# A change to a kernel

A Trainium2 kernel in raw Bass. Each change is traced through the code before it is run; then its result is given, and at the end why.

## The inputs

From the reference program:

~~~python
D_MODEL = 1024
BATCH = 1
SEQ = 256
DEPTH = 1
GRID_W = 64
CTX_LEN = 256
N_DA_HEADS = 4
DA_HEAD_DIM = 64
DA_V_DIM = 2 * DA_HEAD_DIM
QK_WIDTH = N_DA_HEADS * 2 * DA_HEAD_DIM
ATTN_WIDTH = N_DA_HEADS * DA_V_DIM
N_FOURIER_GROUPS = 4
FOURIER_GROUP_DIM = 128
FOURIER_WIDTH = N_FOURIER_GROUPS * FOURIER_GROUP_DIM
MIX_WIDTH = ATTN_WIDTH + FOURIER_WIDTH
IN_PROJ_WIDTH = 2 * QK_WIDTH + ATTN_WIDTH + FOURIER_WIDTH
ROPE_THETA = 10000.0
ROPE_AXIS_DIM = DA_HEAD_DIM // 2
Q_BLOCK = 128
N_GROUPS = 4
EXPERTS_PER_GROUP = 8
N_EXPERTS = N_GROUPS * EXPERTS_PER_GROUP
TOP_K = 2
D_EXPERT = 512
MOE_BLOCK = 128
N_MOD = 6
EPS = 1e-6
DEPTH_2 = 2
N_MIXERS = 4
D_FF = 2816
REL_BUCKETS = 32
REL_MAX_DIST = 2048
REL_HEADS = 8
A_HEADS = 8
A_HEAD_DIM = D_MODEL // A_HEADS
IDX_HEADS = 8
IDX_DIM = 64
TOPK_MAX = 256
A_SPLITS = (D_MODEL, 2 * D_MODEL, 3 * D_MODEL,
            3 * D_MODEL + IDX_HEADS * IDX_DIM,
            3 * D_MODEL + IDX_HEADS * IDX_DIM + IDX_DIM)
def setup_inputs(seed=0):
    out = dict(first_inputs(seed))
    for name, value in second_inputs(seed + 1).items():
        if name != "x":
            out[name + "_2"] = value
    return out
def setup_inputs(seed=0):
    import zlib
    import numpy as np
    out = dict(_drawn_inputs(seed))
    spreads = {}
    factors = {'g_mix_norm': 2.755,
     'lambda_q1': 3.524,
     'lambda_k1': 5.768,
     'g_subln': 3.322,
     'b_router_group': 5.204,
     'b_router_expert': 5.559,
     'b_b_in_2': 3.993,
     'b_ln_g_2': 3.439,
     'b_ln_b_2': 8.0,
     'g_ffn_norm': 3.057,
     'b_b_sp_2': 3.297}
    for name, (base, spread) in spreads.items():
        noise = np.random.default_rng([zlib.crc32(name.encode()), seed]).standard_normal(out[name].shape)
        drawn = base * np.exp(spread * noise) if base else spread * noise
        out[name] = __import__('jax').numpy.asarray(drawn.astype(out[name].dtype))
    for name, factor in factors.items():
        out[name] = (out[name] * factor).astype(out[name].dtype)
    return out
~~~

## The kernel

This version passes the check below. Parts that the changes do not touch are left out, as marked.

~~~python
import math
from contextlib import ExitStack
import numpy as np
import concourse.bass as bass
from concourse import mybir
ALU = mybir.AluOpType
ACT = mybir.ActivationFunctionType
F32 = mybir.dt.float32
F32R = mybir.dt.float32r
AX_X = mybir.AxisListType.X
P = 128
D = 1024
KT = D // P
T = 256
# ... lines 15 to 17 left out
UW = 256
# ... lines 19 to 21 left out
HEADS1, HD1 = 4, 64
NE, DE = 32, 512
SLOTS = 64
NP = NE // 2
EX_RING = 12
EX_UNIT = 2048
TAKES = SLOTS
FF = 2816
FFC = FF // UW
HEADS2 = 8
TOPK = 64
BH = 3072
BT = BH // P
BGROUPS = 8
LAMBDA_INIT = 0.8 - 0.6 * math.exp(-0.3 * 0)
FAR = -1.0e38
TAKEN = -3.0e38
ADA_GROUPS = 4
CONSTS = {}
_at = 0
# ... lines 42 to 48 stand in the diff
FIRST = CONSTS["ones"][1]
U_ADA1 = 0
U_IN = U_ADA1 + 8
U_ADA2 = U_IN + 8
U_OUT = U_ADA2 + 16
U_MOE = U_OUT + 4
U_F = [U_MOE]
U_A = U_F[0] + 3 * FFC
U_AOUT = U_A + 15
U_F.append(U_AOUT + 4)
U_F.append(U_F[1] + 3 * FFC)
U_B = U_F[2] + 3 * FFC
U_BOUT = U_B + 24
U_F.append(U_BOUT + 12)
C_F = [i * FFC for i in range(4)]
C_H = [0, FFC, 2 * FFC, 3 * FFC + 12]
C_HB = 3 * FFC
LOOP = 4
N_UNITS = U_F[3] + 3 * FFC
def gate_unit(u0, ch):
# ... lines 69 to 77 left out
def constants():
    c = np.zeros((P, NCONST), np.float64)
    def put(name, a):
        lo, _ = CONSTS[name]
        c[:a.shape[0], lo:lo + a.shape[1]] = a
    p = np.arange(P)
    put("ident", np.eye(P))
    put("ones", np.ones((P, P)))
    put("flip", np.eye(P)[::-1])
    rot = np.zeros((P, P))
# ... lines 88 to 92 left out
    put("rot", rot)
    tok = np.arange(T)
    inv = (np.float32(10000.0) ** (-np.arange(0, 32, 2, dtype=np.float32) / np.float32(32))).astype(np.float32)
    pos = np.stack([tok // 64, tok % 64]).astype(np.float32)
    ang = (pos[(p % 64) // 32] * inv[(p % 32) % 16][:, None]).astype(np.float32)
    put("cos", np.cos(ang.astype(np.float64)))
    put("sin", np.sin(ang.astype(np.float64)))
    n = np.outer(tok, tok) % T
    cn, sn = np.cos(2 * np.pi * n / T), np.sin(2 * np.pi * n / T)
    for t in range(TT):
        lo = CONSTS["dft_cos"][0] + t * T
        c[:, lo:lo + T] = cn[t * P:(t + 1) * P]
        lo = CONSTS["dft_sin"][0] + t * T
        c[:, lo:lo + T] = sn[t * P:(t + 1) * P]
    m = np.outer(p, p) % P
    put("dft_ccos", np.cos(2 * np.pi * m / P) / math.sqrt(T * P))
    put("dft_csin", -np.sin(2 * np.pi * m / P) / math.sqrt(T * P))
    for t in range(TT):
        lo = CONSTS["causal"][0] + t * T
        c[:, lo:lo + T] = np.where(tok[None, :] <= (t * P + p)[:, None], 0.0, FAR)
    dist = np.maximum(T - 1 - np.arange(512), 0)
    large = 16 + (np.log(np.maximum(dist, 1).astype(np.float32) / np.float32(16)) / np.float32(math.log(2048 / 16))
                  * np.float32(16)).astype(np.int32)
    bucket = np.where(dist < 16, dist, np.minimum(large, 31))
    put("buckets", (np.arange(32)[:, None] == bucket[None, :]).astype(np.float64))
    sel = np.zeros((P, 8))
    for g in range(ADA_GROUPS):
        sel[32 * g, 2 * g] = sel[32 * g + 1, 2 * g + 1] = 1.0
    put("sel", sel)
# ... lines 122 to 127 stand in the diff
          w_router_expert, b_router_expert, w_gate, w_up, w_down, g_final, norm_g_2, final_g_2,
          ffn_w_in_2, ffn_w_out_2, rel_table_2, a_w_in_2, a_w_out_2, b_w_in_2, b_b_in_2, b_ln_g_2,
          b_ln_b_2, b_w_sp_2, b_b_sp_2, b_w_out_2, consts, out):
    stack = ExitStack()
    with stack:
        def sb(name, shape, dt=F32):
            return stack.enter_context(nc.sbuf_tensor(name, shape, dt))
        def sem(name):
            return stack.enter_context(nc.semaphore(name))
        ring = sb("ring", [P, RING, KT * UW])
        xT = sb("xT", [P, KT, T])
        scr = sb("scr", [P, KT * T])
        hT = scr[:, :].rearrange("p (k t) -> p k t", k=KT)
        split_at = nc.sbuf_base
        w_hi, w_lo = sb("w_hi", [P, SPLIT, KT * UW], F32R), sb("w_lo", [P, SPLIT, KT * UW], F32R)
        h_at = nc.sbuf_base
        h_hi, h_lo = sb("h_hi", [P, KT, T], F32R), sb("h_lo", [P, KT, T], F32R)
        hid_at = nc.sbuf_base
        hid_hi, hid_lo = sb("hid_hi", [P, 2, 2, T], F32R), sb("hid_lo", [P, 2, 2, T], F32R)
        gated_at = nc.sbuf_base
        gated = sb("gated", [P, 6 * 512])
# ... lines 149 to 154 stand in the diff
        acc = stack.enter_context(nc.psum_tensor("acc", [P, KT, T], F32))
        wk = stack.enter_context(nc.psum_tensor("wk", [P, 4, 512], F32))
        accf = acc[:, :, :].rearrange("p k t -> p (k t)")
        def const(name):
            lo, hi = CONSTS[name]
            return con[:, lo:hi]
        sel = const("sel")
        ident, ones, rot, flip = const("ident"), const("ones"), const("rot"), const("flip")
        cosT, sinT = const("cos"), const("sin")
        dft_cos = const("dft_cos").rearrange("p (t n) -> p t n", t=TT)
        dft_sin = const("dft_sin").rearrange("p (t n) -> p t n", t=TT)
        dft_ccos, dft_csin = const("dft_ccos"), const("dft_csin")
        causal = const("causal").rearrange("p (t n) -> p t n", t=TT)
        buckets = const("buckets")
        groups = const("groups")
        before, slots = const("before"), const("slots")
        used = [0]
        def area(n, at=None):
            if at is None:
# ... lines 174 to 176 left out
            return arena[:, at:at + n]
# ... lines 178 to 211 left out
        std = sb("std", [P, T + TT])
# ... lines 213 to 218 left out
        dve_step, act_step = sem("dve_step"), sem("act_step")
# ... lines 220 to 230 left out
        sq_ready, ss_ready, std_ready = sem("sq_ready"), sem("ss_ready"), sem("std_ready")
# ... lines 232 to 241 left out
        sc_ps, max_ready, exp_ready, attn_ready = (sem("sc_ps"), sem("max_ready"), sem("exp_ready"),
                                                   sem("attn_ready"))
        at_ps, at_ready, pv_ps, pv_ready = sem("at_ps"), sem("at_ready"), sem("pv_ps"), sem("pv_ready")
        sub_sq, sub_ss, sub_std, sub_done = sem("sub_sq"), sem("sub_ss"), sem("sub_std"), sem("sub_done")
        resid_ready, bank_whole = sem("resid_ready"), sem("bank_whole")
        rt_ps, rt_sb, rt_max, rt_exp, rt_g = sem("rt_ps"), sem("rt_sb"), sem("rt_max"), sem("rt_exp"), sem("rt_g")
        gt_ps, gt_sb, gt_out, gates_in = sem("gt_ps"), sem("gt_sb"), sem("gt_out"), sem("gates_in")
        silu_ready, hidden_ready, tail_in = sem("silu_ready"), sem("hidden_ready"), sem("tail_in")
        h2_ps, h2_ready, rank_ps, rank_ready = sem("h2_ps"), sem("h2_ready"), sem("rank_ps"), sem("rank_ready")
        ex_in = [sem(f"ex_in{j}") for j in range(EX_RING)]
        ex_done, pick_ready = sem("ex_done"), sem("pick_ready")
        xg_ps, xg_ready = sem("xg_ps"), sem("xg_ready")
        ex_silu, ex_hidden, turned_ps, turned_ready = (sem("ex_silu"), sem("ex_hidden"), sem("turned_ps"),
                                                       sem("turned_ready"))
        y0_ps, y_ready = sem("y0_ps"), sem("y_ready")
        spread_ps, spread_ready, spread_done = sem("spread_ps"), sem("spread_ready"), sem("spread_done")
        fb_in, fb_up, fb_silu, fb_mul, fb_hidden, fb_down = (sem("fb_in"), sem("fb_up"), sem("fb_silu"),
                                                             sem("fb_mul"), sem("fb_hidden"), sem("fb_down"))
        bias_in = sem("bias_in")
        rel_used, mask_ready = sem("rel_used"), sem("mask_ready")
# ... lines 262 to 267 stand in the diff
        ln_mean, ln_var, ln_std, ln_ready = sem("ln_mean"), sem("ln_var"), sem("ln_std"), sem("ln_ready")
        first_closed = sem("first_closed")
        sp_ps, sp_done = sem("sp_ps"), sem("sp_done")
        fin_ps, fin_sb, out_done = sem("fin_ps"), sem("fin_sb"), sem("out_done")
        reldist_dram = nc.dram_tensor("reldist_dram", (HEADS2, 512), F32, kind="Internal").ap()
        gates_dram = nc.dram_tensor("gates_dram", (NE, T), F32, kind="Internal").ap()
        base1 = area(8192)
        x_rows, c_rows = base1[:, 0:2048], base1[:, 2048:4096]
        cT = base1[:, 4096:6144].rearrange("p (k t) -> p k t", k=KT)
        hcT = base1[:, 6144:8192].rearrange("p (k t) -> p k t", k=KT)
        x_rows = x_rows.rearrange("p (a d) -> p a d", a=TT)
        c_rows = c_rows.rearrange("p (a d) -> p a d", a=TT)
        prob = base1[:, 0:2048].rearrange("p (b m k) -> p b m k", b=2, m=2)
        attn = base1[:, 2048:3072].rearrange("p (b k) -> p b k", b=2)
        attnT = base1[:, 3072:5120].rearrange("p (b k t) -> p b k t", b=2, k=4)
        heads_o = base1[:, 5120:6144].rearrange("p (h t) -> p h t", h=4)
        dft_sb = base1[:, 6144:8192].rearrange("p (g a n) -> p g a n", g=4, a=2)
        mixT = area(2048).rearrange("p (k t) -> p k t", k=KT)
        raw = mixT
        qT = area(1024).rearrange("p (k t) -> p k t", k=4)
# ... lines 288 to 294 left out
        gates = arena[:, 0:NE * T].rearrange("p (e t) -> p e t", e=NE)
        lg = arena[:, 8192:8264].rearrange("p (t n) -> p t n", t=2)
        rt = arena[:, 8264:8264 + 512]
        gT = arena[:, 8800:9056]
        fb_w = arena[:, 11648:17792].rearrange("p (w n) -> p w n", w=3)
# ... lines 300 to 311 left out
        def ex_slot(j):
# ... lines 313 to 317 left out
            return arena[:, at:at + EX_UNIT]
# ... lines 319 to 324 left out
        flag = stack.enter_context(nc.sbuf_tensor("flag", [P, 1], mybir.dt.int32))
        used[0] = 0
        qA = area(2048).rearrange("p (k t) -> p k t", k=8)
        kA = area(2048).rearrange("p (k t) -> p k t", k=8)
        vA = area(2048).rearrange("p (k f) -> p k f", k=2)
        qiA = area(1024).rearrange("p (k t) -> p k t", k=4)
        kiA = area(256)
        wiA = area(16).rearrange("p (t h) -> p t h", t=2)
        bias = area(3072).rearrange("p (h j) -> p h j", h=8)
        score = area(512).rearrange("p (t k) -> p t k", t=2)
        amask = area(512).rearrange("p (t k) -> p t k", t=2)
        relb = area(1024).rearrange("p (b k) -> p b k", b=2)
        lgA = area(1024).rearrange("p (b t k) -> p b t k", b=2, t=2)
        prA = area(1024).rearrange("p (b t k) -> p b t k", b=2, t=2)
        ptA = area(1024).rearrange("p (b k t) -> p b k t", b=2, k=2)
        mixA = area(2048).rearrange("p (k t) -> p k t", k=8)
        top8 = area(16).rearrange("p (t k) -> p t k", t=2)
        stA = area(64)
        used[0] = 0
        uB = area(6144).rearrange("p (k t) -> p k t", k=BT)
        vB = area(6144).rearrange("p (t f) -> p t f", t=2)
        wspT = area(1024).rearrange("p (g t) -> p g t", g=8)
# ... lines 347 to 353 stand in the diff
        sil = gated[:, 0:1024].rearrange("p (b m t) -> p b m t", b=2, m=2)
        hid = gated[:, 1024:2048].rearrange("p (b m t) -> p b m t", b=2, m=2)
        spb = scr[:, 0:512].rearrange("p (j t k) -> p j t k", j=2, t=2)
        ropea = scr[:, 0:1024].rearrange("p (b k t) -> p b k t", b=2, k=2)
        ropeb = scr[:, 1024:2048].rearrange("p (b k t) -> p b k t", b=2, k=2)
        stdh, rstdh = gated[:, 0:1024], gated[:, 1024:2048]
        nmax, nbias, sums, rsum = (sm(16).rearrange("p (s m) -> p s m", m=2) for _ in range(4))
        reltab = sb("reltab", [32, HEADS2])
        reldist = gated[0:HEADS2, 0:512]
        rstd_ctx, std_ctx = gated[:, 1024:1024 + T], gated[:, 1280:1280 + T]
        mod_rows = gated[:, 2048:2560]
        rows2d = lambda v: v.rearrange("(r q) -> r q", q=P)
        ROWS = [(rows1[0:48, :], rows2d(b_ada[0])), (rows1[48:56, :], rows2d(g_mix_norm[0])),
                (rows1[56:64, :], rows2d(g_ffn_norm[0])), (rows1[64:72, :], rows2d(g_final)),
                (rows1[72:120, :], norm_g_2.rearrange("l n (r q) -> (l n r) q", q=P)),
                (rows1[120:128, :], rows2d(final_g_2)),
                (rows2[0:24, :], rows2d(b_b_in_2[0, 0:BH])), (rows2[24:48, :], rows2d(b_ln_g_2[0])),
                (rows2[48:72, :], rows2d(b_ln_b_2[0])), (rows2[72:73, :], g_subln),
                (rows3[0:1, :], lambda_q1), (rows3[1:2, :], lambda_q2),
# ... lines 373 to 382 left out
        ada_v = w_ada[0].rearrange("(k p) (b f) -> b k p f", p=P, f=KT * UW)
        in_v = w_in[0].rearrange("(k p) (u f) -> u p k f", p=P, f=UW)
        out_v = w_out[0].rearrange("(k p) (u f) -> u p k f", p=P, f=UW)
        gate_v = w_gate[0].rearrange("e (k p) (u f) -> u e p k f", p=P, f=UW)
        up_v = w_up[0].rearrange("e (k p) (u f) -> u e p k f", p=P, f=UW)
# ... lines 388 to 391 left out
        ffin_v = [ffn_w_in_2[i // 2, i % 2].rearrange("(k p) (u f) -> u p k f", p=P, f=UW) for i in range(4)]
        ffout_v = [ffn_w_out_2[i // 2, i % 2].rearrange("(u k p) f -> u p k f", p=P, k=2) for i in range(4)]
        aout_v = a_w_out_2[0].rearrange("(k p) (u f) -> u p k f", p=P, f=UW)
        ain_v = a_w_in_2[0].rearrange("(k p) f -> p k f", p=P)
        bin_v = b_w_in_2[0].rearrange("(k p) (u f) -> u p k f", p=P, f=UW)
        bout_v = b_w_out_2[0].rearrange("(u k p) f -> u p k f", p=P, k=2)
        A_UNITS = [3072, 3328, 3584] + [UW * u for u in range(12)]
        def slot_cols(u, w=UW):
# ... lines 400 to 402 left out
        fin = arena[:, 0:2048]
        sq2 = arena[:, 0:2048]
        std3, rstd3 = arena[:, 2048:2048 + T], arena[:, 2560:2560 + T]
        mix_hi = nc.alloc_sbuf_tensor_at("mix_hi", [P, KT, T], F32R, offset=gated_at)
        mix_lo = nc.alloc_sbuf_tensor_at("mix_lo", [P, KT, T], F32R, offset=hid_at)
        u_scaled_sb = nc.alloc_sbuf_tensor_at("u_scaled_sb", [P, 2, 2, T], F32, offset=hid_at)
        def halves(hi, v, w=UW, rows=False):
# ... lines 410 to 415 left out
        def split_high(v, i=None):
            if v >= split_of(N_UNITS):
                return
            u, n = unit_of(v), KT * (136 if v == TAIL else UW)
# ... lines 420 to 425 left out
            nc.scalar.activation(w_hi[:, v % SPLIT, 0:n], ring[:, u % RING, 0:n], ACT.Copy).then_inc(w_hi_ready, 1)
        def split_low(v, i=None, eng=nc.vector):
            if v >= split_of(N_UNITS):
                return
            u, n = unit_of(v), KT * (136 if v == TAIL else UW)
# ... lines 431 to 435 left out
        block = stack.enter_context(nc.Block())
# ... lines 437 to 447 left out
        def _(sp):
# ... lines 449 to 528 left out
            for a, lo in enumerate(A_UNITS):
# ... lines 530 to 535 left out
                else:
                    fetch(u, slot_cols(u), ain_v[:, :, lo:lo + UW])
# ... lines 538 to 554 left out
        def _(pe):
# ... lines 556 to 592 left out
            def first_rows3(dst, v, fresh):
                wh, wl = halves(w_hi, v), halves(w_lo, v)
                for t in range(TT):
                    r = slice(t * P, (t + 1) * P)
                    for k in range(KT):
                        if t == 0:
                            pe.wait_ge(h_hi_ready, fresh + k + 1)
                        mm(dst[:, t * UW:(t + 1) * UW], h_hi[:, k, r], wh[:, k, :], start=t == 0 and k == 0, stop=False,
                           skip_group_check=True)
                        mm(dst[:, t * UW:(t + 1) * UW], h_hi[:, k, r], wl[:, k, :], start=False, stop=False,
                           skip_group_check=True)
                for t in range(TT):
                    r = slice(t * P, (t + 1) * P)
                    for k in range(KT):
                        if t == 0:
                            pe.wait_ge(h_lo_ready, fresh + k + 1)
                        last = mm(dst[:, t * UW:(t + 1) * UW], h_lo[:, k, r], wh[:, k, :], start=False, stop=False,
                                  skip_group_check=True)
                return last
            def project_rows3(dst, v, close_row=None, closes=True):
                wh, wl = halves(w_hi, v), halves(w_lo, v)
                for t in range(TT):
                    r = slice(t * P, (t + 1) * P)
                    for k in range(KT):
                        last = triple(dst[:, t * UW:(t + 1) * UW], (h_hi[:, k, r], h_lo[:, k, r]),
# ... lines 618 to 627 left out
            def project_rows(dst, w, src):
                for t in range(TT):
                    for k in range(KT):
                        last = mm(dst[:, t * UW:(t + 1) * UW], src[:, k, t * P:(t + 1) * P], w[:, k, :],
# ... lines 632 to 699 left out
            pe.wait_ge(std_ready, 1)
# ... lines 701 to 730 left out
            for r in range(4):
                pe.wait_ge(grp_out, r + 1)
                if r == 0:
                    pe.wait_ge(std_ready, 2)
# ... lines 735 to 845 left out
            mm(wk[:, 3, 0:NE], before, chosen[0], start=True, stop=True)
            mm(wk[:, 3, NE:2 * NE], ones, chosen[0], start=True, stop=False)
            mm(wk[:, 3, NE:2 * NE], before, chosen[1], start=False, stop=True)
# ... lines 849 to 873 left out
            def expert_pair(p, i):
# ... lines 875 to 881 left out
                for s in range(4):
                    both_in(s)
                    for q in range(4):
                        k = 4 * (s % 2) + q
                        for j in range(2):
                            own = slice(j * SLOTS, (j + 1) * SLOTS)
# ... lines 888 to 900 left out
                for s in range(2):
                    both_in(4 + s)
                    for half in range(2):
                        for f in range(2):
                            for j in range(2):
                                own = slice(j * SLOTS, (j + 1) * SLOTS)
# ... lines 907 to 954 left out
            def swiglu(u0, c0, ch0, n, j_norm, before_last=None):
                fresh = KT * (j_norm + 1)
                def gate_up(u, ch, i):
                    for j in range(2):
# ... lines 959 to 964 left out
                        elif ch == 1 and i is None:
                            pe.wait_ge(std_ready, j_norm + 4)
# ... lines 967 to 1019 left out
            pe.wait_ge(std_ready, 5)
# ... lines 1021 to 1063 left out
                    last = mm(o, vA[:, k, h * P:(h + 1) * P], ptA[:, h % 2, k, :], start=(k == 0), stop=(k == 1))
                last.then_inc(apv_ps, 1)
            a_scores(0)
            a_scores(1)
            for h in range(HEADS2):
                if h + 2 < HEADS2:
                    a_scores(h + 2)
                a_turn(h)
                if h >= 1:
                    a_values(h - 1)
            a_values(HEADS2 - 1)
            pe.wait_ge(mix_lo_ready, 2 + HEADS2)
            for a in range(4):
                last = project3(accf[:, a * 512:(a + 1) * 512], split(U_AOUT + a), src=(mix_hi, mix_lo))
                last.then_inc(unit_done, 1)
            feed(1, 2)
            def turn_wsp():
                pe.wait_ge(wsp_masked, 1)
                for gr in range(BGROUPS):
                    last = nc.tensor.transpose(wkf[:, 4 + gr // 2, (gr % 2) * P:(gr % 2 + 1) * P], wsp[:, gr, :], ident)
# ... lines 1084 to 1090 stand in the diff
                v = split(U_B + a)
                if a == 0:
                    pe.wait_ge(wsp_ready, 1)
                first_banks.append(b)
                if a == 0:
                    return first_rows3(b, v, 5 * KT)
                return project_rows3(b, v, closes=False)
            for a in range(3):
                n = g[0]
                pe.wait_ge(grp_out, n - 3)
                open_rows(wk[:, n % 4, :], a).then_inc(unit_done, 1)
# ... lines 1102 to 1109 stand in the diff
                last.then_inc(first_closed, 1)
            for j in range(2):
                last = mm(accf[:, j * 512:(j + 1) * 512], ones,
                          wspT[:, 4 * j:4 * j + 4, :].rearrange("p g t -> p (g t)"), start=True, stop=True)
            last.then_inc(w1_ps, 1)
            for a in range(3, 12):
                v = split(U_B + a)
                group(lambda b: project_rows3(b, v, lambda b, t: close_row(b, t, a)), ends_unit=True)
            for a in range(12, 24):
                v = split(U_B + a)
                group(lambda b: project3(b, v), ends_unit=True)
            pe.wait_ge(ln_ready, 2)
            pe.wait_ge(grp_out, g[0])
            def spatial(q):
                if q >= 4:
                    pe.wait_ge(sp_done, q - 3)
                for j in range(2):
                    f = 2 * q + j
                    for t in range(TT):
                        last = mm(wk[:, q % 4, j * T + t * P:j * T + (t + 1) * P], vB[:, t, f * P:(f + 1) * P],
# ... lines 1130 to 1149 left out
        def _(act):
            chain = [0]
            def link(ins):
                chain[0] += 1
                ins.then_inc(act_step, 1)
                act.wait_ge(act_step, chain[0])
# ... lines 1156 to 1165 left out
            A(cols[:, 0:P], accf[:, 16:16 + P], ACT.Copy).then_inc(cols_ready, 1)
            A(cols[:, P + 16:P + NR2], accf[:, 16 + P:NR2 + P], ACT.Copy).then_inc(cols_ready, 1)
            A(lam_cols[0:64, :], accf[0:64, 256:260], ACT.Copy).then_inc(cols_ready, 1)
            def mod_row(b, done, bank):
# ... lines 1170 to 1172 left out
                A(mod_rows, accf[:, bank * 512:(bank + 1) * 512], ACT.Copy).then_inc(modrow_ready, 1)
# ... lines 1174 to 1178 left out
            def root(n, ps, dst=std):
                act.wait_ge(ss_ready, n + 1)
                A(dst[:, 0:T], ps, ACT.Sqrt, bias=eps_col, scale=1.0 / D).then_inc(std_ready, 1)
# ... lines 1182 to 1192 left out
            def fold(j, gcol, before=lambda c: None):
                for c in range(4):
                    before(c)
                    act.wait_ge(resid_ready, 4 * (j + 1) + c + 1)
                    for k in (2 * c, 2 * c + 1):
                        A(h_hi[:, k, :], xT[:, k, :], ACT.Copy, scale=gcol[:, k:k + 1]).then_inc(h_hi_ready, 1)
# ... lines 1199 to 1203 left out
            def fold_root(j, bank):
# ... lines 1205 to 1208 left out
                A(std[:, 0:n], wk[:, bank, 0:n], ACT.Sqrt, bias=eps_col if j else eps2_col, scale=1.0 / D).then_inc(std_ready, 1)
# ... lines 1210 to 1215 left out
            A(w_hi[:, 0, 0:KT * UW // 2], ring[:, U_IN % RING, 0:KT * UW // 2], ACT.Copy).then_inc(first_hi, 1)
# ... lines 1217 to 1223 left out
            A(w_hi[:, 0, KT * UW // 2:], ring[:, U_IN % RING, KT * UW // 2:], ACT.Copy).then_inc(w_hi_ready, 1)
# ... lines 1225 to 1237 left out
            def take(dst, unit=None, two=False, scale=1.0):
                b = bank(unit)
                A(dst, b.rearrange("p (k t) -> p k t", k=2) if two else b, ACT.Copy, scale=scale).then_inc(grp_out, 1)
# ... lines 1241 to 1244 left out
            for c in range(4):
                last = A(cT[:, 2 * c:2 * c + 2, :].rearrange("p k t -> p (k t)"), accf[:, c * 512:(c + 1) * 512], ACT.Copy)
# ... lines 1247 to 1259 left out
            A(reldist[:, :], accf[0:HEADS2, 512:1024], ACT.Copy).then_inc(reldist_sb, 1)
# ... lines 1261 to 1265 left out
            for j in range(2):
                take(vv[:, 2:4, j * UW:(j + 1) * UW], two=True)
                take(vv[:, 0:2, j * UW:(j + 1) * UW], U_IN + 4 + j, two=True)
                if j == 0:
                    split_high(7)
            for j in range(2):
                take(ff[:, :, j * UW:(j + 1) * UW], U_IN + 6 + j, two=True)
# ... lines 1273 to 1277 left out
            for pair in range(2):
                b = bank()
                A(half(mixT[:, 4 + 2 * pair:6 + 2 * pair, :]), b, ACT.Copy)
                A(half(h_hi[:, 4 + 2 * pair:6 + 2 * pair, :]), b, ACT.Copy).then_inc(grp_out, 1)
# ... lines 1282 to 1289 left out
            def turned(s):
# ... lines 1291 to 1294 left out
                A(attnT[:, h % 2, :, t * P:(t + 1) * P],
                  accf[:, 0:512].rearrange("p (k t) -> p k t", k=4),
                  ACT.Copy).then_inc(at_ready, 1)
            def head_out(h):
                act.wait_ge(pv_ps, h + 1)
                A(heads_o[:, h, :], accf[:, 1536 + (h % 2) * T:1536 + (h % 2 + 1) * T], ACT.Copy).then_inc(pv_ready, 1)
# ... lines 1301 to 1330 left out
            A(h_hi[:, 0:4, :], mixT[:, 0:4, :], ACT.Copy).then_inc(mix_hi_ready, 1)
# ... lines 1332 to 1336 left out
            A(lg, wk[:, 1, 0:128].rearrange("p (t n) -> p t n", t=2)[:, :, 0:36], ACT.Copy).then_inc(rt_sb, 1)
            act.wait_ge(h2_ps, 1)
            A(h2[:, 0, :, :], accf[:, 0:D].rearrange("p (q k) -> p k q", k=KT), ACT.Copy).then_inc(h2_ready, 1)
# ... lines 1340 to 1346 left out
            def gathered(p, i, half):
                n = 2 * p + half + 1
                act.wait_ge(xg_ps, n if i is None else i * 4 + n)
                A(xg[:, p % 2, 4 * half:4 * half + 4, :].rearrange("p k s -> p (k s)"), wk[:, 1, :],
                  ACT.Copy).then_inc(xg_ready, 1)
            def expert_pair(p, i):
# ... lines 1353 to 1360 left out
                A(y_rows[:, 0:512], wk[:, 2, :], ACT.Copy).then_inc(y_ready, 1)
# ... lines 1362 to 1368 left out
            with act.If(act.value_load(flag[0:1, 0:1], min_val=0, max_val=1)):
                act.wait_ge(gt_ps, 1)
                A(gT[0:NE, :], wk[0:NE, 2, 0:T], ACT.Copy).then_inc(gt_sb, 1)
# ... lines 1372 to 1374 left out
                for q in range(4):
                    act.dma_start(gates[:, 8 * q:8 * q + 8, :],
                                  gates_dram[8 * q:8 * q + 8, :].rearrange("(o e) t -> o e t", o=1)
                                  .to_broadcast([P, 8, T])).then_inc(gates_in, 16)
# ... lines 1379 to 1382 left out
            def swiglu(u0, c0, n, j_norm):
# ... lines 1384 to 1391 left out
                def high(ch, i):
                    act.wait_ge(hidden_ready, c0 + ch + 1 if i is None else i * LOOP + (c0 + ch + 1))
                    A(hid_hi[:, ch % 2, :, :], hid[:, ch % 2, :, :], ACT.Copy).then_inc(hid_hi_ready, 1)
# ... lines 1395 to 1435 left out
            for a in range(4):
                b = bank(U_A + 11 + a)
                for t in range(TT):
                    last = A(vA[:, t, a * UW:(a + 1) * UW], b[:, t * UW:(t + 1) * UW], ACT.Copy,
# ... lines 1440 to 1450 left out
            def a_turned(h):
# ... lines 1452 to 1454 left out
                A(ptA[:, h % 2, :, :].rearrange("p k t -> p (k t)"), wk[:, 2 + h % 2, :], ACT.Copy).then_inc(apt_ready, 1)
            def a_out(h):
                act.wait_ge(apv_ps, h + 1)
                o = accf[:, (h % 2) * 512:(h % 2) * 512 + T]
                A(mixA[:, h, :], o, ACT.Copy)
                A(mix_hi[:, h, :], o, ACT.Copy).then_inc(apv_ready, 1)
            a_exps(0)
            for h in range(HEADS2):
                if h + 1 < HEADS2:
                    a_exps(h + 1)
                a_turned(h)
                if h >= 1:
                    a_out(h - 1)
            a_out(HEADS2 - 1)
            fold(2, norm2[:, 16:24], lambda c: c < 3 and split_high(VA + 15 + c))
            split_high(VA + 18)
            swiglu(U_F[1], C_F[1], FFC, 2)
            act.wait_ge(resid_ready, 16)
            act.dma_start(wsp, b_w_sp_2[0].rearrange("g t s -> t g s")).then_inc(wsp_in, 16)
            act.dma_start(bspb, b_b_sp_2[0].rearrange("(o g) t -> o g t", o=1).to_broadcast([P, BGROUPS, P])).then_inc(wsp_in, 16)
            fold(3, norm2[:, 24:32])
            split_high(after_feed(1))
# ... lines 1477 to 1488 stand in the diff
                if a < 3:
                    act.wait_ge(first_closed, a + 1)
                for t in range(TT):
                    last = A(vB[:, t, a * UW:(a + 1) * UW], b[:, t * UW:(t + 1) * UW], ACT.Gelu_apprx_tanh,
                             scale=rstd[:, T + t:T + t + 1], accum_out=stB[:, 12 * t + a:12 * t + a + 1])
                last.then_inc(grp_out, 1)
                if a == 1:
                    act.wait_ge(w1_ps, 1)
                    A(wsum.rearrange("p g t -> p (g t)"), accf[:, 0:1024], ACT.Copy).then_inc(w1_ready, 1)
                if a < 11:
                    split_high(VB + a + 1)
            for a in range(12):
                act.wait_ge(grp_out, 43 + 12 + a + 1)
                for m in range(2):
                    last = A(uB[:, 2 * a + m, :], u_scaled_sb[:, a % 2, m, :], ACT.Gelu_apprx_tanh,
                             bias=bu_cols[:, 2 * a + m:2 * a + m + 1])
                last.then_inc(u_ready, 1)
                split_high(VB + 12 + a)
                if a == 0:
                    act.wait_ge(ln_mean, 1)
                if a in (0, 2, 4, 6):
# ... lines 1510 to 1513 left out
                    A(sqB[:, 0:BH // 2], vB[:, t, hf * (BH // 2):(hf + 1) * (BH // 2)], ACT.Square,
                      bias=stB[:, 26 + t:27 + t], accum_out=stB[:, 28 + q:29 + q]).then_inc(ln_var, 1)
                if a == 8:
                    act.wait_ge(ln_mean, 2)
                    A(stB[:, 34:36], stB[:, 32:34], ACT.Sqrt, bias=eps_col, scale=1.0 / BH).then_inc(ln_std, 1)
            def pair_high(q):
# ... lines 1520 to 1522 left out
                A(hid_hi[:, q % 2, :, :], uB[:, 2 * q:2 * q + 2, :], ACT.Copy).then_inc(hid_hi_ready, 1)
# ... lines 1524 to 1535 left out
            A(fin[:, 0:D], accf[:, 0:D], ACT.Copy).then_inc(fin_sb, 1)
            act.wait_ge(fin_ps, 2)
            A(fin[:, D:2 * D], accf[:, D:2 * D], ACT.Copy).then_inc(fin_sb, 1)
        @block.gpsimd
        def _(pool):
            def low(dst, src, hi, ready):
                nc.gpsimd.tensor_tensor(dst, src, hi.bitcast(F32), ALU.subtract).then_inc(ready, 1)
            def hidden(ch0, n):
                def one(ch, i):
                    pool.wait_ge(hid_hi_ready, ch0 + ch + 1 if i is None else i * LOOP + (ch0 + ch + 1))
                    low(hid_lo[:, ch % 2, :, :], hid[:, ch % 2, :, :], hid_hi[:, ch % 2, :, :], hid_lo_ready)
# ... lines 1547 to 1558 left out
            for r in range(4):
# ... lines 1560 to 1565 left out
                nc.gpsimd.tensor_tensor(ropeb[:, r % 2, :, :], raw[:, 2 * r:2 * r + 2, :],
                                        cosT.rearrange("p (o t) -> p o t", o=1).to_broadcast([P, 2, T]),
                                        ALU.mult).then_inc(rope_cos, 1)
            pool.wait_ge(grp_out, 20)
            low(h_lo[:, 4:8, :], mixT[:, 4:8, :], h_hi[:, 4:8, :], mix_lo_ready)
# ... lines 1571 to 1573 left out
            for h in range(HEADS2):
                pool.wait_ge(apv_ready, h + 1)
                low(mix_lo[:, h, :], mixA[:, h, :], mix_hi[:, h, :], mix_lo_ready)
# ... lines 1577 to 1581 left out
            for q in range(BT // 2):
                pool.wait_ge(hid_hi_ready, C_HB + q + 1)
                low(hid_lo[:, q % 2, :, :], uB[:, 2 * q:2 * q + 2, :], hid_hi[:, q % 2, :, :], hid_lo_ready)
            hidden(C_H[3], FFC)
        @block.vector
        def _(dve):
            chain = [0]
            def link(ins):
                chain[0] += 1
                ins.then_inc(dve_step, 1)
                dve.wait_ge(dve_step, chain[0])
# ... lines 1593 to 1602 left out
            dve.wait_ge(std_ready, 1)
            link(V.reciprocal(rstd[:, 0:T], std[:, 0:T]))
            V.tensor_tensor(hT, xT[:, :, :], rstd[:, 0:T].rearrange("p (o t) -> p o t", o=1).to_broadcast([P, KT, T]),
                            ALU.mult).then_inc(x_scaled, 1)
            def modulation(lo, hi):
                for j in range(2):
                    for b in range(lo // 16, hi // 16):
                        at = 1024 + 32 * b
                        last = V.tensor_tensor(
                            mod[:, 16 * b:16 * b + 16, j].rearrange("p (g c) -> p c g", g=4),
                            accf[:, at:at + 32].rearrange("p (c g j) -> p c g j", c=4, g=4)[:, :, :, j],
                            ada_b[:, 16 * b:16 * b + 16].rearrange("p (g c) -> p c g", g=4), ALU.add)
# ... lines 1615 to 1617 left out
            for j in range(2):
                last = V.scalar_tensor_tensor(a_mix[:, j, :], mod[:, 8:16, j], 1.0, g_mix, ALU.add, ALU.mult)
            last.then_inc(mod_ready, 1)
            dve.wait_ge(mod_ready, 1)
            def norm(n, src, dst, gcol):
                dve.wait_ge(std_ready, n + 1)
                link(V.reciprocal(rstd[:, 0:T], std[:, 0:T]))
# ... lines 1625 to 1627 left out
            half = KT * UW // 2
            def shifted(k):
                return V.tensor_scalar(hcT[:, k, :], hT[:, k, :], a_mix[:, 0, k:k + 1], mod[:, k, 0:1], ALU.mult, ALU.add)
# ... lines 1631 to 1651 left out
            dve.wait_ge(std_ready, 2)
# ... lines 1653 to 1659 left out
            link(V.tensor_scalar(neg_lam, neg_lam, -LAMBDA_INIT, None, ALU.add))
            for v in range(SPLIT + 1, 8):
                split_low(v)
            for r in range(4):
# ... lines 1664 to 1666 left out
                link(V.tensor_tensor(tmp, accf[:, r * 512:(r + 1) * 512].rearrange("p (k t) -> p k t", k=2),
                                     sinT.rearrange("p (o t) -> p o t", o=1).to_broadcast([P, 2, T]), ALU.mult))
                dst = qT[:, 2 * r:2 * r + 2, :] if r < 2 else kT[:, 2 * r - 4:2 * r - 2, CTX:CTX + T]
                V.tensor_tensor(dst, tmp, ropeb[:, r % 2, :, :], ALU.add).then_inc(rope_done, 1)
            def maxima(s):
                dve.wait_ge(sc_ps, s + 1)
                link(V.tensor_reduce(out=nmax[:, s, :], in_=wk[:, 2 * (s % 2):2 * (s % 2) + 2, :], op=ALU.max, axis=AX_X))
                V.tensor_scalar(nbias[:, s, :], nmax[:, s, :], -(HD1 ** -0.5), None, ALU.mult).then_inc(max_ready, 1)
            def combine(s):
# ... lines 1676 to 1681 left out
                V.scalar_tensor_tensor(attn[:, s % 2, :], prob[:, s % 2, 0, :], rsum[:, s, 0:1], prob[:, s % 2, 1, :],
                                       ALU.mult, ALU.add).then_inc(attn_ready, 1)
# ... lines 1684 to 1691 left out
            V.scalar_tensor_tensor(a_ffn, mod[:, 32:40, 0], 1.0, g_ffn, ALU.add, ALU.mult).then_inc(mod_ready, 1)
# ... lines 1693 to 1705 left out
            for a in range(4):
                dve.wait_ge(unit_done, U_OUT + a + 1)
                for m in (2 * a, 2 * a + 1):
                    last = V.scalar_tensor_tensor(xT[:, m, :], acc[:, m, :], mod[:, 16 + m, 0:1], xT[:, m, :],
                                                  ALU.mult, ALU.add)
# ... lines 1711 to 1716 left out
            for t in range(TT):
# ... lines 1718 to 1724 left out
                link(V.tensor_reduce(out=gmax, in_=lg[:, t, 0:4], op=ALU.max, axis=AX_X))
                V.tensor_scalar(gneg, gmax, -1.0, None, ALU.mult)
                link(V.scalar_tensor_tensor(pick, lg[:, t, 0:4], gmax, groups[:, 0:4], ALU.is_equal, ALU.mult))
                link(V.tensor_reduce(out=first, in_=pick, op=ALU.min, axis=AX_X))
                link(V.tensor_scalar(pick, groups[:, 0:4], first, None, ALU.is_equal))
                link(V.tensor_scalar(off, pick, 1.0e30, -1.0e30, ALU.mult, ALU.add))
                V.memset(rt[:, e0 + 32:e0 + 40], -2.0e30)
                for gr in range(4):
                    last = V.tensor_scalar(rt[:, e0 + 8 * gr:e0 + 8 * gr + 8], lg[:, t, 4 + 8 * gr:12 + 8 * gr],
                                           pick[:, gr:gr + 1], off[:, gr:gr + 1], ALU.mult, ALU.add)
# ... lines 1735 to 1742 left out
            for t in range(TT):
# ... lines 1744 to 1749 left out
                link(V.scalar_tensor_tensor(e2, e2, 1.0, gsum, ALU.add, ALU.mult))
# ... lines 1751 to 1756 left out
            for t in range(TT):
                last = V.scalar_tensor_tensor(rank[:, t, :], wk[:, 3, NE * t:NE * (t + 1)], 1.0, rt[:, 80 * t:80 * t + NE],
                                              ALU.add, ALU.mult)
            link(last)
            link(V.tensor_scalar(rank, rank, -1.0, None, ALU.add))
            V.scalar_tensor_tensor(over, rank, float(TAKES), rt[:, 256:320].rearrange("p (t e) -> p t e", t=TT),
                                   ALU.is_ge, ALU.mult)
            link(V.tensor_reduce(out=most, in_=wk[:, 3, 64:64 + NE], op=ALU.max, axis=AX_X))
            V.tensor_scalar(flag[:, :], most, float(TAKES), None, ALU.is_gt).then_inc(rank_ready, 1)
            def choose(p, i):
                for j in range(2):
                    e = 2 * p + j if i is None else i * 4 + (2 * p + j)
                    for t in range(TT):
                        V.tensor_scalar(pick_at[:, t, j * SLOTS:(j + 1) * SLOTS], slots, r_rank[:, e, t:t + 1], None,
# ... lines 1771 to 1773 left out
            def turned_pick(p, i):
                dve.wait_ge(spread_ps, p + 1 if i is None else i * 2 + (p + 1))
                V.tensor_copy(spread[:, p % 2, :], wk[:, 0, 0:T])
                for j in range(2):
                    own = slice(j * SLOTS, (j + 1) * SLOTS)
# ... lines 1779 to 1822 left out
            def added(dst, sq):
                link(V.tensor_tensor(sq[:, 0:4 * T], sq[:, 0:4 * T], sq[:, 4 * T:8 * T], ALU.add))
                link(V.tensor_tensor(sq[:, 0:2 * T], sq[:, 0:2 * T], sq[:, 2 * T:4 * T], ALU.add))
                return V.tensor_tensor(dst, sq[:, 0:T], sq[:, T:2 * T], ALU.add)
            def fold(j, gcol, resid, next_split=None):
# ... lines 1828 to 1839 left out
                if j == 0:
                    dve.wait_ge(y_done, 4)
                    link(added(sq_sum[:, 0:T], sq2))
                    last = V.scalar_tensor_tensor(sq_sum[:, 0:T], sq_sum[:, T:2 * T], EPS, sq_sum[:, 0:T], ALU.mult,
                                                  ALU.add)
                last.then_inc(sum_ready, 1)
            def fold_root(j):
                dve.wait_ge(std_ready, j + 4)
                n = T + TT if j in (1, 4) else T
                V.reciprocal(rstd[:, 0:n], std[:, 0:n]).then_inc(rstd_ready, 1)
                dve.wait_ge(rstd_ready, j + 1)
            def by_rstd():
                return rstd[:, 0:T].rearrange("p (o t) -> p o t", o=1).to_broadcast([P, 2, T])
# ... lines 1853 to 1895 left out
            def moe_resid(c):
                for m in (2 * c, 2 * c + 1):
                    last = V.scalar_tensor_tensor(xT[:, m, :], acc[:, m, :], mod[:, 40 + m, 0:1], xT[:, m, :],
                                                  ALU.mult, ALU.add)
# ... lines 1900 to 1912 left out
            def ffn_resid(n, c):
                m = slice(2 * c, 2 * c + 2)
                whole(n if n < 3 else 4, c, U_F[n] + 3 * FFC)
                V.scalar_tensor_tensor(xT[:, m, :], acc[:, m, :], 0.5, xT[:, m, :], ALU.mult, ALU.add).then_inc(resid_ready, 1)
# ... lines 1917 to 1946 left out
            for t in range(TT):
                for pair in range(2):
                    for odd in range(2):
                        dve.wait_ge(grp_out, g0 + 5 + r)
                        for j in range(2):
                            h = 4 * pair + 2 * j + odd
                            ins = V.scalar_tensor_tensor(score[:, t, :], relb[:, r % 2, j * T:(j + 1) * T],
                                                         wiA[:, t, h:h + 1], score[:, t, :], ALU.mult, ALU.add)
# ... lines 1955 to 1959 left out
            link(V.tensor_tensor(score, score, causal, ALU.add))
# ... lines 1961 to 1978 left out
            def a_maxima(h):
# ... lines 1980 to 1982 left out
                link(V.tensor_tensor(lgA[:, h % 2, :, :], wk[:, h % 2, :].rearrange("p (t k) -> p t k", t=2), amask,
                                     ALU.add))
                link(V.tensor_reduce(out=stA[:, 32 + 2 * h:34 + 2 * h], in_=lgA[:, h % 2, :, :], op=ALU.max, axis=AX_X))
# ... lines 1986 to 1995 left out
            for h in range(HEADS2):
                if h + 1 < HEADS2:
                    a_maxima(h + 1)
                a_normal(h)
            def a_resid(a):
                dve.wait_ge(unit_done, U_AOUT + a + 1)
                V.tensor_tensor(xT[:, 2 * a:2 * a + 2, :], acc[:, 2 * a:2 * a + 2, :],
                                xT[:, 2 * a:2 * a + 2, :], ALU.add).then_inc(resid_ready, 1)
                if a < 2:
                    split_low(VA + 15 + a)
            fold(2, norm2[:, 16:24], a_resid, VA + 17)
            split_low(VA + 18)
            swiglu(U_F[1], C_F[1], C_H[1], FFC, 2)
            fold(3, norm2[:, 24:32], lambda c: ffn_resid(1, c), after_feed(1) - 1)
            split_low(after_feed(1))
            swiglu(U_F[2], C_F[2], C_H[2], FFC, 3)
            fold(4, norm2[:, 32:40], lambda c: ffn_resid(2, c), after_feed(2) - 1)
            split_low(after_feed(2))
            fold_root(4)
# ... lines 2015 to 2020 stand in the diff
                    if 2 + f * 10 // BT != a:
                        continue
                    V.scalar_tensor_tensor(affB[:, f, :], wsum[:, f // 3, :], lnb_cols[:, f:f + 1], bspb[:, f // 3, :],
                                           ALU.mult, ALU.add)
            dve.wait_ge(grp_out, 43 + 12)
            link(V.tensor_reduce(out=stB[:, 24:26], in_=stB[:, 0:24].rearrange("p (t a) -> p t a", t=2),
                                 op=ALU.add, axis=AX_X))
            V.tensor_scalar(stB[:, 26:28], stB[:, 24:26], -1.0 / BH, None, ALU.mult).then_inc(ln_mean, 1)
            def scaled_u(a):
                dve.wait_ge(unit_done, U_B + 12 + a + 1)
                if a >= 2:
                    dve.wait_ge(u_ready, a - 1)
                V.tensor_tensor(u_scaled_sb[:, a % 2, :, :], wk[:, (43 + 12 + a) % 4, :].rearrange("p (m t) -> p m t", m=2),
                                by_rstd(), ALU.mult).then_inc(grp_out, 1)
            for a in range(12, 19):
                scaled_u(a - 12)
                split_low(VB + a)
            dve.wait_ge(ln_var, 4)
            V.tensor_reduce(out=stB[:, 32:34], in_=stB[:, 28:32].rearrange("p (t a) -> p t a", t=2),
                            op=ALU.add, axis=AX_X).then_inc(ln_mean, 1)
# ... lines 2041 to 2045 left out
            for t in range(TT):
                V.tensor_scalar(vB[:, t, :], vB[:, t, :], stB[:, 26 + t:27 + t], stB[:, 36 + t:37 + t],
                                ALU.add, ALU.mult).then_inc(ln_ready, 1)
# ... lines 2049 to 2053 left out
            def spatial(q):
                dve.wait_ge(sp_ps, q + 1)
                for j in range(2):
                    f = 2 * q + j
                    y = spb[:, j, :, :]
                    last = V.scalar_tensor_tensor(
                        y, wk[:, q % 4, j * T:(j + 1) * T].rearrange("p (t k) -> p t k", t=2), lng_cols[:, f:f + 1],
                        affB[:, f, :].rearrange("p (o t) -> p o t", o=1).to_broadcast([P, 2, P]), ALU.mult, ALU.add)
# ... lines 2062 to 2072 left out
            def b_resid(c):
                m = slice(2 * c, 2 * c + 2)
                whole(3, c, U_BOUT + 12)
                V.tensor_tensor(xT[:, m, :], acc[:, m, :], xT[:, m, :], ALU.add).then_inc(resid_ready, 1)
# ... lines 2077 to 2083 left out
_INS = ["x", "c", "ctx", "c_ctx", "w_ada", "b_ada", "g_mix_norm", "g_ffn_norm", "w_in", "lambda_q1", "lambda_k1",
        "lambda_q2", "lambda_k2", "g_subln", "w_fourier", "w_out", "w_router_group", "b_router_group",
        "w_router_expert", "b_router_expert", "w_gate", "w_up", "w_down", "g_final", "norm_g_2", "final_g_2",
        "ffn_w_in_2", "ffn_w_out_2", "rel_table_2", "a_w_in_2", "a_w_out_2", "b_w_in_2", "b_b_in_2", "b_ln_g_2",
# ... lines 2088 to 2107 left out
~~~

## The check

Each version is built for the chip and then run in the instruction-level simulator with its race detector on. The run must end, and the outputs must be finite and agree with the reference within bounds. A version can fail by a data race, a semaphore race, a deadlock, NaN or inf, wrong values, a read of memory that it has not written, or a refusal by the build. The simulator fills memory that was never written with NaN and refuses most reads of bytes that still belong to an earlier tile. The race detector takes semaphore waits and drains, with what follows from them, as order. Queue order serves between TensorE's matmuls and transposes, except in the row-tile case below; on another engine it does not order a compute instruction's write after an earlier compute instruction's read, whatever the distance. It also counts as data races, when nothing orders them, two engines on one PSUM bank and 32-partition quadrant, reads included; two matmuls from different row tiles of one tiling mode into one bank and quadrant; and two Pool instructions in which different Q7 cores both read or both write the same 16 partitions, the cores being counted from each operand's start partition. A wait on an engine's compute instruction covers its earlier compute instructions. Most reads of SBUF or PSUM bytes last written under another tensor's name are refused, padding included.

## Change 1, to the kernel above

~~~diff
--- before.py
+++ after.py
@@ -42,7 +42,7 @@
 for _name, _w in (("ident", P), ("sel", 8), ("ones", P), ("buckets", 512), ("rot", P), ("flip", P), ("cos", T), ("sin", T),
                   ("dft_cos", TT * T), ("dft_sin", TT * T), ("dft_ccos", P), ("dft_csin", P),
                   ("causal", TT * T), ("groups", 8),
-                  ("before", P), ("slots", SLOTS)):
+                  ("before", P), ("slots", SLOTS), ("parts", 4)):
     CONSTS[_name] = (_at, _at + _w)
     _at += _w
 NCONST = _at
@@ -122,6 +122,8 @@
     put("groups", np.tile(np.arange(8)[None, :] - 99.0, (P, 1)))
     put("before", np.triu(np.ones((P, P)), 1))
     put("slots", np.tile(np.where(np.arange(SLOTS) < TAKES, np.arange(SLOTS), -7)[None, :], (P, 1)))
+    low = np.array([[0, 1, 0, 1], [0, 0, 1, 1]]).T
+    put("parts", np.stack([low[:, 0], 1 - 2 * low[:, 0], low[:, 1], 1 - 2 * low[:, 1]], axis=1))
     return c.astype(np.float32)
 def build(nc, x, c, ctx, c_ctx, w_ada, b_ada, g_mix_norm, g_ffn_norm, w_in, lambda_q1, lambda_k1,
           lambda_q2, lambda_k2, g_subln, w_fourier, w_out, w_router_group, b_router_group,
@@ -149,6 +151,7 @@
         con = sb("con", [P, NCONST])
         cols = sb("cols", [P, 2 * P])
         small = sb("small", [P, 352])
+        arena_at = nc.sbuf_base
         arena = sb("arena", [P, 18432])
         ex_ring = nc.alloc_sbuf_tensor_at("ex_ring", [P, 2 * SPLIT, EX_UNIT], F32, offset=split_at)
         h2 = nc.alloc_sbuf_tensor_at("h2", [P, TT, KT, P], F32, offset=h_at)
@@ -262,6 +265,7 @@
         a_ps, a_max, a_exp, a_norm = sem("a_ps"), sem("a_max"), sem("a_exp"), sem("a_norm")
         apt_ps, apt_ready, apv_ps, apv_ready = (sem("apt_ps"), sem("apt_ready"), sem("apv_ps"),
                                                 sem("apv_ready"))
+        std_high, bin_high, bin_ready = sem("std_high"), sem("bin_high"), sem("bin_ready")
         wsp_in, wsp_masked, wsp_ps, wsp_ready = (sem("wsp_in"), sem("wsp_masked"), sem("wsp_ps"),
                                                  sem("wsp_ready"))
         w1_ps, w1_ready, binrow_in = sem("w1_ps"), sem("w1_ready"), sem("binrow_in")
@@ -347,7 +351,13 @@
         bspb = area(1024).rearrange("p (g t) -> p g t", g=8)
         wsum = area(1024).rearrange("p (g t) -> p g t", g=8)
         wsp = area(1024).rearrange("p (g t) -> p g t", g=8)
-        binrow = arena[0:1, 15360:15360 + BH]
+        binrow = arena[0:4, 15360:15360 + BH]
+        spb4 = arena[0:4, 6144:6144 + BH]
+        bin4 = nc.alloc_sbuf_tensor_at("bin4", [4, BH], F32R, offset=arena_at)[:, :]
+        binh = nc.alloc_sbuf_tensor_at("binh", [4, BH], F32R, offset=arena_at + 4 * 9216)[:, :]
+        std4 = nc.alloc_sbuf_tensor_at("std4", [4, T], F32R, offset=arena_at + 4 * BH)[:, :]
+        stdh4 = nc.alloc_sbuf_tensor_at("stdh4", [4, T], F32R, offset=arena_at + 4 * (BH + T))[:, :]
+        parts = const("parts")[0:4, :]
         stB = sm(64)
         affB = gated[:, 0:BT * P].rearrange("p (k t) -> p k t", k=BT)
         sqB = scr
@@ -1084,7 +1094,7 @@
                 last.then_inc(wsp_ps, 1)
             feed(2, 3, turn_wsp)
             def close_row(b, t, a):
-                return mm(b[:, t * UW:(t + 1) * UW], std[0:1, t * P:(t + 1) * P], binrow[0:1, a * UW:(a + 1) * UW],
+                return mm(b[:, t * UW:(t + 1) * UW], std4[:, t * P:(t + 1) * P], bin4[:, a * UW:(a + 1) * UW],
                           start=False, stop=True, skip_group_check=True)
             first_banks = []
             def open_rows(b, a):
@@ -1102,8 +1112,7 @@
                 if a == 1:
                     totals(4, (n + 2) % 4)
                 g[0] += 1
-            pe.wait_ge(std_ready, 8)
-            pe.wait_ge(binrow_in, 16)
+            pe.wait_ge(bin_ready, 1)
             for a in range(3):
                 for t in range(TT):
                     last = close_row(first_banks[a], t, a)
@@ -1477,12 +1486,16 @@
             swiglu(U_F[2], C_F[2], FFC, 3)
             act.wait_ge(wsp_ps, 1)
             A(wspT.rearrange("p g t -> p (g t)"), wk[:, 2:4, :].rearrange("p b n -> p (b n)"), ACT.Copy).then_inc(wsp_ready, 1)
-            act.dma_start(binrow, b_b_in_2[:, BH:2 * BH]).then_inc(binrow_in, 16)
+            act.dma_start(binrow, b_b_in_2[:, BH:2 * BH].to_broadcast([4, BH])).then_inc(binrow_in, 16)
             fold(4, norm2[:, 32:40])
             split_high(after_feed(2))
             VB = split_of(U_B) + SPLIT
             fold_root(4, 2)
             split_high(VB)
+            act.wait_ge(std_ready, 8)
+            A(stdh4, std[0:4, 0:T], ACT.Copy).then_inc(std_high, 1)
+            act.wait_ge(binrow_in, 16)
+            A(binh, binrow, ACT.Copy).then_inc(bin_high, 1)
             act.wait_ge(rstd_ready, 5)
             for a in range(12):
                 b = bank(U_B + a)
@@ -2015,6 +2028,13 @@
             VB = split_of(U_B) + SPLIT
             for a in range(12):
                 split_low(VB + a)
+                if a == 0:
+                    dve.wait_ge(std_high, 1)
+                    link(V.tensor_scalar(spb4[:, 0:T], stdh4.bitcast(F32), parts[:, 1:2], None, ALU.mult))
+                    V.scalar_tensor_tensor(std4, std[0:4, 0:T], parts[:, 0:1], spb4[:, 0:T], ALU.mult, ALU.add)
+                    dve.wait_ge(bin_high, 1)
+                    link(V.tensor_scalar(spb4, binh.bitcast(F32), parts[:, 3:4], None, ALU.mult))
+                    V.scalar_tensor_tensor(bin4, binrow, parts[:, 2:3], spb4, ALU.mult, ALU.add).then_inc(bin_ready, 1)
                 if a == 2:
                     dve.wait_ge(w1_ready, 1)
                 for f in range(BT):
~~~

### Trace

1. The diff, hunk by hunk.
 - CONSTS gains "parts", 4 columns. NCONST goes from 3536 to 3540, and `con` grows 16 bytes per partition.
 - constants(): a 4x4 block is put in rows 0:4 of "parts".
 - `arena_at = nc.sbuf_base` is taken just before `arena`.
 - Three semaphores are added: std_high, bin_high, bin_ready.
 - binrow becomes arena[0:4, 15360:18432]. spb4 is arena[0:4, 6144:9216]. bin4, binh, std4 and stdh4 are F32R aliases at arena floats 0:3072, 9216:12288, 3072:3328 and 3328:3584.
 - close_row multiplies std4 by bin4 (K=4, F32R) instead of std by binrow (K=1, F32).
 - PE's waits on std_ready 8 and binrow_in 16 become one wait on bin_ready 1.
 - ACT: the binrow DMA is broadcast to 4 rows, and copies into stdh4 and binh are added.
 - DVE: four instructions at a == 0 of the VB loop.

2. Is the arithmetic right? `low` is 4x2, with columns [0,1,0,1] and [0,0,1,1]. The columns of "parts" are l0, 1-2·l0, l1, 1-2·l1. Row with l0=0: spb4 = +stdh, std4 = 0·std + stdh. Row with l0=1: spb4 = -stdh, std4 = std - stdh. The same holds for bin4 with l1. The four products sum to (high+low)·(high+low), so the value is the full std·bias. Rows 0:4 of std must be equal for this. The code scales with rstd on every partition, as reciprocals of std, which fits a sum broadcast by `ones`. Values close.

3. Do the aliases lie where they should? `arena_at` is the base immediately before `arena`, the same form as split_at and h_at. cols (1024 bytes) and small (1408 bytes) stand between con and arena, both multiples of 32, so the 16 extra bytes leave the arena's own start equal to the recorded base. binh ends at float 12288, where wspT begins. The regions of bin4, std4, stdh4, binh, spb4 and binrow are pairwise disjoint: 0:3072, 3072:3328, 3328:3584, 9216:12288, 6144:9216, 15360:18432.

4. Who writes each name before its read? stdh4 and binh are written by ACT and read by DVE after std_high and bin_high. std4 and bin4 are written by DVE and read by PE after bin_ready. spb4 and binrow stay under the name arena, written by DVE and by the DMA. The DMA is issued after `act.wait_ge(wsp_ps, 1)`, so wsp (15360:16384) has been read by the transposes. All reads match names.

5. Are the operands legal? VectorE inputs all start at partition 0, so no two start in different quadrants. The pointer scalars are [4,1] F32 columns. Both PE operands are F32R on 4 partitions, and the free size is 128 stationary and 256 moving. The F32R bytes are written by ACT or DVE as F32R outputs, as w_hi is by ACT. The bank is the one the group already uses, and the row tile starts at partition 0. No refusal appears here.

6. Does vB overwrite spb4 or binh too early? ACT's a=0 writes vB[:, 0, 0:256] at 6144:6400 and vB[:, 1, 0:256] at 9216:9472. It first does `act.wait_ge(first_closed, a + 1)`. PE increments first_closed only after `pe.wait_ge(bin_ready, 1)`, and bin_ready sits on the last DVE reader of spb4 and binh. Closed.

7. Does uB overwrite bin4 or std4 while PE reads them? The last close_row is at a=11. ACT writes uB first after grp_out 43+12+1, which scaled_u(0) raises after unit_done U_B+13. TensorE completes matmuls in program order, so every close_row is finished. Closed.

8. Is there a cycle? ACT runs fold_root(4, 2), split_high(VB), then the stdh4 copy. split_high(VB) reuses the slot of unit U_B. Its wait is in lines left out, but the unit's completion comes from `open_rows(wk[:, n % 4, :], a).then_inc(unit_done, 1)`, ahead of PE's bin_ready wait. DVE's split_low(VB) needs the same. DVE's w1_ready wait comes only at a == 2. The chain ACT → DVE → PE → first_closed → ACT has no back edge in the printed lines.

9. Did the removed PE waits guard anything else? std_ready 8 covered the totals bank 2 read by ACT, and DVE's reads of acc before `mm(accf[:, j * 512...` . bin_ready follows std_high, which follows std_ready 8 on ACT, and it follows DVE's own earlier reads. binrow_in is awaited by ACT before binh, and bin_high carries it to DVE. Closed.

10. DVE's four new instructions, one at a time.
 - D1: `link(V.tensor_scalar(spb4[:, 0:T], ...))` writes spb4[:, 0:256] and is waited on through dve_step.
 - D2: `V.scalar_tensor_tensor(std4, std[0:4, 0:T], parts[:, 0:1], spb4[:, 0:T], ...)` reads spb4[:, 0:256]. It carries no then_inc and no link.
 - `dve.wait_ge(bin_high, 1)`.
 - D3: `link(V.tensor_scalar(spb4, binh.bitcast(F32), ...))` writes spb4[:, 0:3072], which contains 0:256.
 - D4 reads spb4 after D3's link.
 Question: what orders D3's write after D2's read of bytes 0:1024 of arena float 6144 on partitions 0:4?

11. Test of the candidates. link() waits on dve_step counts, and the last count before D3 is D1's, which precedes D2. bin_high is raised by ACT's copy into binh, which waits on std_ready 8 and binrow_in 16. Neither descends from D2, since ACT waits on nothing DVE signals after D1. D3's own link makes later instructions wait for D3, not D3 for D2. No explicit drain stands between them. The check states that on an engine other than TensorE queue order does not order a compute instruction's write after an earlier compute instruction's read at any distance. The pair D2-read, D3-write is thus unordered. The Trainium skill's Vector page describes a per-op DRAIN only as a start-to-start gap, not as a fence, so it supplies no order to rely on.

12. The remaining places. D2's read of std versus ACT's next std write goes through bin_ready and PE. D2's write of std4 is covered for PE by D4's increment. D3's write of spb4 against older contents of 6144:9216 (qiA, bias) follows PE and ACT waits made long before on DVE. No second fault is seen.

13. Weighing. The arithmetic, aliases, name rule and wait graph hold. The one fault is the reuse of spb4[:, 0:256] by D3 while D2 is unwaited, and it stands on every schedule because no edge exists. The forecast is a data race in SBUF on the Vector engine, before the first close_row.

Verdict before the run: it fails with a data race (chance of passing: 7 in 100).

### Result

The version failed with a data race.

~~~text
RaceCondition: Single-core race (core 0)
WRITE(arena) without proper synchronization with prior op READ(arena) which is DVE instruction #807, but this WRITE is only synchronized with DVE instructions through #806.
Prior Instruction I-13788 : DVE TensorScalarPtr wait:S[dve_step]>=140 out=[dt.float32r@std4_53_set:[[256, 4], [1, 256]]] in=[dt.float32@std_set:[[258, 4], [1, 256]], dt.float32@con_set+3536:[[3540, 4], [1, 1]], dt.float32@arena_set+6144:[[18432, 4], [1, 256]]] op0=AluOpType.mult reverse0=False op1=AluOpType.add reverse1=False apply_transpose=False is_tensor_scalar_addr=False is_scalar_tensor_tensor=True is_tensor_tensor_scan=False negate_second_output=False 
Current Instruction I-13790 : DVE TensorScalarPtr wait:S[bin_high]>=1 out=[dt.float32@arena_set+6144:[[18432, 4], [1, 3072]]] in=[dt.float32@binh_52_set:[[3072, 4], [1, 3072]], dt.float32@con_set+3539:[[3540, 4], [1, 1]]] op0=AluOpType.mult reverse0=False op1=AluOpType.bypass reverse1=False apply_transpose=False is_tensor_scalar_addr=False is_scalar_tensor_tensor=False is_tensor_tensor_scan=False negate_second_output=False  update:S[dve_step]++1
~~~

## Trying a fix

Step 11 found it: instruction #807 (I-13788) is D2, which reads 256 floats at arena 6144; I-13790 is D3, which rewrites them, ordered only through #806, D1's link. The repair can make D3 wait for D2; linking D2 does so at the unguarded read.

~~~diff
--- before.py
+++ after.py
@@ -2032,5 +2032,5 @@
                     dve.wait_ge(std_high, 1)
                     link(V.tensor_scalar(spb4[:, 0:T], stdh4.bitcast(F32), parts[:, 1:2], None, ALU.mult))
-                    V.scalar_tensor_tensor(std4, std[0:4, 0:T], parts[:, 0:1], spb4[:, 0:T], ALU.mult, ALU.add)
+                    link(V.scalar_tensor_tensor(std4, std[0:4, 0:T], parts[:, 0:1], spb4[:, 0:T], ALU.mult, ALU.add))
                     dve.wait_ge(bin_high, 1)
                     link(V.tensor_scalar(spb4, binh.bitcast(F32), parts[:, 3:4], None, ALU.mult))
~~~

link raises dve_step on D2 and makes the Vector engine wait for that count before D3, so the read precedes the write. The count comes from chain, so later links stay consistent, and the new wait depends on D2 alone, so it adds no cycle. D4's bin_ready still covers D2 for PE and, through first_closed, for ACT's vB writes. A later fault could still be hidden behind the stopped run, most likely in left-out lines. Chance of passing: 89 in 100.

The patched version passed the check.

The pass confirms that linking D2 removes the race; the patched version was not run on a chip. The patch cures the fault: D3 overwrites what D2 reads, so the wait adds only needed order. It keeps the whole change. The printed lines show no second place to mend. The remaining risk that the forecast placed in left-out lines was a guess.

## Why change 1 failed

The check's rule decides: on engines other than TensorE, queue order does not order a compute instruction's write after an earlier compute instruction's read. Before the change these four instructions and the scratch `spb4` did not exist, so neither access of the reported pair was there.

Harm on a chip is unclear. The Trainium skill's Vector page calls the per-op DRAIN a start-to-start gap and reports a stale same-engine read-after-write without a semaphore.

The trace in hindsight. Steps 10 and 11 decided it: they name the pair and the missing edge. One small slip is in step 6: "bin_ready sits on the last DVE reader of spb4 and binh". It sits on the instruction that writes `bin4`, which reads `binrow`, `parts` and `spb4`; the last reader of `binh` is the linked `tensor_scalar` before it, so the conclusion holds. Step 8 leaned on left-out waits in `split_high` and `split_low`, and step 12 on unprinted older waits. The pass of the patched version settles those doubts for the simulator only.

To carry over. When a change reuses one scratch range for two successive computations on an engine other than TensorE, check that a semaphore wait or a drain covers the last reader of the first before the second writes. A `link` on the first producer does not cover its consumer.
